# A change to a kernel

A Trainium2 kernel in Tile for eight cores. Each change is traced through the code before it is run; then its result is given, and at the end why.

## The inputs

From the reference program:

~~~python
D_MODEL = 1024
BATCH = 1
SEQ = 128
DEPTH = 1
DEC_BATCH = 1
DEC_SEQ = 1024
PAST_LEN = 128
GRID_W = 64
POS_BASE = 10000.0
D_SSD = 1024
SSD_HEAD_DIM = 64
SSD_HEADS = D_SSD // SSD_HEAD_DIM
SSD_GROUPS = 2
SSD_HPG = SSD_HEADS // SSD_GROUPS
SSD_STATE = 128
SSD_CONV = 3
SSD_CHUNK = 128
SSD_CONV_DIM = D_SSD + 2 * SSD_GROUPS * SSD_STATE
D_SGU = 1024
SGU_GROUPS = 8
SGU_GROUP_DIM = D_SGU // SGU_GROUPS
SGU_CHUNK = 128
D_FF = 4 * D_MODEL
D_IN_PROJ = D_SSD + SSD_CONV_DIM + 2 * SSD_HEADS + 2 * D_SGU + 2 * D_MODEL
DN_ALPHA = (2.0 * DEPTH) ** 0.25
DN_BETA = (8.0 * DEPTH) ** -0.25
EPS = 1e-5
kernel_name = 'hybrid_ssd_sgu_diffusion_step'
~~~

The reference program's inputs, by name, type and shape, before any split over the cores:

~~~text
x_prompt: bfloat16 [1, 128, 1024]
x_sample: bfloat16 [1, 1024, 1024]
state_ssd_fwd: bfloat16 [1, 1, 16, 64, 128]
state_ssd_bwd: bfloat16 [1, 1, 16, 64, 128]
c: bfloat16 [1, 1024]
c_ctx: bfloat16 [1024]
w_ada: bfloat16 [1, 1024, 6144]
b_ada: bfloat16 [1, 6144]
w_in: bfloat16 [1, 1024, 6688]
conv_w: bfloat16 [1, 3, 1536]
conv_b: bfloat16 [1, 1536]
dt_bias_fwd: bfloat16 [1, 16]
dt_bias_bwd: bfloat16 [1, 16]
a_log_fwd: bfloat16 [1, 16]
a_log_bwd: bfloat16 [1, 16]
d_skip: bfloat16 [1, 16]
ssd_norm_w: bfloat16 [1, 1024]
sgu_ln_g: bfloat16 [1, 1024]
sgu_ln_b: bfloat16 [1, 1024]
w_spatial: bfloat16 [1, 8, 128, 128]
b_spatial: bfloat16 [1, 8, 128]
w_proj_a: bfloat16 [1, 1024, 1024]
w_proj_b: bfloat16 [1, 1024, 1024]
w_out: bfloat16 [1, 1024, 1024]
ln1_g: bfloat16 [1, 1024]
ln1_b: bfloat16 [1, 1024]
w_ff1: bfloat16 [1, 1024, 4096]
w_ff2: bfloat16 [1, 4096, 1024]
ln2_g: bfloat16 [1, 1024]
ln2_b: bfloat16 [1, 1024]
~~~

## The kernel

This version passes the check below.

~~~python
import numpy as np
import ml_dtypes
import concourse.bass as bass
from concourse import mybir
BF = mybir.dt.bfloat16
F32 = mybir.dt.float32
AF = mybir.ActivationFunctionType
ALU = mybir.AluOpType
AX = mybir.AxisListType
GRP = [list(range(8))]
ds = bass.ds
ALPHA = float(2.0 ** 0.25)
EPS = 1e-5
T = 1152
NT = 144
HT = 72
SO = 1
PO = 1027
TW = 1156
def input_shard_spec():
    return {}
def _consts():
    c = np.zeros((128, 3 * 128 + 36 + 512), np.float32)
    c[:, 0:128] = np.eye(128)
    j = np.arange(128)
    c[:, 128:256] = (j[:, None] <= j[None, :])
    c[:, 256:384] = (j[:, None] >= j[None, :])
    for q in range(108):
        c[q, 384 + q % 36] = -1.0
    m = np.where(c[:, 128:256] > 0, 0.0, -30000.0)
    c[:, 420:676] = np.concatenate([m, m], 1)
    c[:, 676:932] = np.concatenate([m.T, m.T], 1)
    q = 256
    omega = (1.0 / (10000.0 ** (np.arange(q, dtype=np.float32) / q))).astype(np.float32)
    r = np.arange(16, dtype=np.float32)[:, None] * omega
    col = np.arange(64, dtype=np.float32)[:, None] * omega
    p = np.zeros((80, 2048), np.float32)
    p[0:16, 0:512] = np.concatenate([np.sin(r), np.cos(r)], -1)
    p[16:80, 512:1024] = np.concatenate([np.sin(col), np.cos(col)], -1)
    t = np.arange(1024)
    p[t // 64, 1024 + t] = 1.0
    p[16 + t % 64, 1024 + t] = 1.0
    return c.astype(ml_dtypes.bfloat16), p.astype(ml_dtypes.bfloat16)
def kernel(tc, ins, outs):
    nc = tc.nc
    pe, act, dve, pool, sp = nc.tensor, nc.scalar, nc.vector, nc.gpsimd, nc.sync
    cst, post = _consts()
    cst_d = nc.inline_tensor(cst, name="cst_tab")
    pos_d = nc.inline_tensor(post, name="pos_tab")
    pid = nc.partition_id()
    from contextlib import ExitStack
    def mm(out, lhsT, rhs, start, stop, **kw):
        return pe.matmul(out, lhsT, rhs, start=start, stop=stop, **kw)
    def bc(ap, shape):
        return ap.to_broadcast(shape)
    win = ins["w_in"][0].rearrange("(k p) n -> p k n", p=128)
    wada = ins["w_ada"][0].rearrange("(k p) n -> p k n", p=128)
    SYNC = mybir.DependencyInfo(mybir.DependencyClass.Sync, mybir.DependencyReason.DATA)
    st = ExitStack()
    with st:
        P = st.enter_context(tc.tile_pool(name="P", bufs=1))
        PS = st.enter_context(tc.tile_pool(name="PS", bufs=8, space=bass.MemoryType.PSUM))
        W = st.enter_context(tc.tile_pool(name="W", bufs=4))
        X = st.enter_context(tc.tile_pool(name="X", bufs=1))
        cnt = [0]
        def sm(shape=(128, 512), dt=F32):
            cnt[0] += 1
            return PS.tile(list(shape), dt, name="sm%d" % cnt[0], tag="sm")
        def pt(name, shape, dt=BF, pool_=None, tag=None):
            return (pool_ or P).tile(list(shape), dt, name=name, tag=tag or name)
        mall1 = pt("mall1", [128, 8, 4], F32)
        mall2 = pt("mall2", [128, 8, 8], F32)
        strecv = pt("strecv", [128, 8, 18], F32)
        bcr = pt("bcr", [128, 8, 288])
        sa = pt("sa", [128, 8, 288])
        ra = pt("ra", [128, 8, 288])
        sb = pt("sb", [128, 8, 288])
        rb = pt("rb", [128, 8, 288])
        hsend = pt("hsend", [128, 256])
        hr = pt("hr", [128, 8, 256])
        cst_ = ExitStack()
        cc = cst_.enter_context(
            tc.collective(
                replica_groups=GRP,
                shared_outs=[mall1[:], mall2[:], strecv[:], bcr[:], ra[:], rb[:], hr[:]],
                sems=7,
            )
        )
        sems = list(cc.sems)
        def gather(i, out, in_, pat="R p f -> S p R f"):
            inc = cc.remote_dma_broadcast_einops(out, in_, remote_sem=sems[i], repeat=pat)
            cc.wait_inc(sems[i], inc, acquire=[out])
        def a2a(i, out, in_):
            inc = cc.remote_dma_broadcast_einops(out, in_, remote_sem=sems[i], rearrange="R p S f -> S p R f")
            cc.wait_inc(sems[i], inc, acquire=[out])
        A = tc.tile_pool(name="A", bufs=1)
        a = A.__enter__()
        queue = []
        def bulk(out, in_):
            d = sp.dma_start(out=out, in_=in_)
            if len(queue) >= 3:
                tc.add_manual_dep(d.ins, queue[-3].ins.name, SYNC, reason="few loads in flight")
            queue.append(d)
        man = ExitStack()
        ET = mybir.EngineType
        man.enter_context(tc.manual_schedule(engines={ET.PE, ET.Activation, ET.DVE, ET.Pool}))
        cs = pt("cs", [128, 932])
        crow = pt("crow", [16, 128])
        act.dma_start(out=cs[:, 0:420], in_=cst_d[:, 0:420])
        act.dma_start(out=crow[0:8, :], in_=ins["c_ctx"].rearrange("(k p) -> k p", p=128))
        act.dma_start(out=crow[8:16, :], in_=ins["c"][0].rearrange("(k p) -> k p", p=128))
        algf = pt("algf", [128, 32], BF)
        for i, n in enumerate(["fwd", "bwd"]):
            act.dma_start(out=algf[:, 16 * i : 16 * i + 16], in_=bc(ins["a_log_" + n][:, :], [128, 16]))
        ada = W.tile([128, 8, 1024], BF, name="ada", tag="w")
        bulk(ada[:, :, 0:256], wada[:, :, ds(pid * 256, 256)])
        pos = pt("pos", [80, 2048], BF, a, tag="Hb")
        bulk(pos[:], pos_d[:])
        bada = pt("bada", [1, 768], BF)
        pool.dma_start(out=bada[:, 0:256], in_=ins["b_ada"][:, ds(pid * 256, 256)])
        xraw = pt("xraw", [128, 9, 1024], BF, X, tag="S4")
        xsv = ins["x_sample"][0].rearrange("(c p) f -> p c f", p=128)
        bulk(xraw[:, 8, :], ins["x_prompt"][0])
        for i in range(4):
            bulk(xraw[:, 2 * i : 2 * i + 2, :], xsv[:, 2 * i : 2 * i + 2, :])
        wblk = {}
        offs = {"x": pid * 128 + 1024, "u": pid * 128 + 2592, "z": pid * 128, "ga": pid * 128 + 4640, "gb": pid * 128 + 5664}
        def ldblk(n):
            wblk[n] = pt("w_" + n, [128, 8, 128], BF, a)
            bulk(wblk[n][:], win[:, :, ds(offs[n], 128)])
        ldblk("x")
        wC = pt("wC", [128, 8, 256], BF, a, tag="xst")
        bulk(ada[:, :, 768:1024], win[:, :, 2048:2304])
        bulk(wC[:], win[:, :, 2304:2560])
        wv = pt("wv", [128, 8, 132], BF, a)
        bulk(wv[:, :, 0:128], win[:, :, ds(pid * 128 + 3616, 128)])
        bulk(wv[:, :, 128:130], win[:, :, ds(pid * 2 + 2560, 2)])
        bulk(wv[:, :, 130:132], win[:, :, ds(pid * 2 + 2576, 2)])
        ldblk("u")
        bulk(ada[:, :, 256:768], wada[:, :, ds(pid * 512 + 2048, 512)])
        ldblk("z")
        xown = pt("xown", [128, 1024], BF, a, tag="zs")
        bulk(xown[:], ins["x_sample"][0, ds(pid * 128, 128), :])
        xownp = pt("xownp", [16, 1024], BF, a, tag="G")
        bulk(xownp[:], ins["x_prompt"][0, ds(pid * 16, 16), :])
        pown = pt("pown", [80, 128], BF, a)
        bulk(pown[:], pos_d[:, ds(1024 + pid * 128, 128)])
        ldblk("ga")
        ldblk("gb")
        sp.dma_start(out=cs[:, 420:932], in_=cst_d[:, 420:932])
        h0 = pt("h0", [128, 2, 128], BF, a)
        for i, n in enumerate(["fwd", "bwd"]):
            sp.dma_start(out=h0[:, i, :], in_=ins["state_ssd_" + n][0, 0][ds(pid * 2, 2)].rearrange("h p n -> (h p) n"))
        wsp = pt("wsp", [128, 128], BF)
        sp.dma_start(out=wsp[:], in_=ins["w_spatial"][0, ds(pid, 1)].squeeze(0))
        bln = pt("bln", [128, 128], BF)
        sp.dma_start(out=bln[:], in_=bc(ins["sgu_ln_b"][:, ds(pid * 128, 128)], [128, 128]))
        bsp = pt("bsp", [1, 128], BF)
        sp.dma_start(out=bsp[:], in_=ins["b_spatial"][0, ds(pid, 1), :])
        R2 = pt("R2", [40, 128], BF)
        for i, n in enumerate(["ssd_norm_w", "ln1_g", "ln1_b", "ln2_g", "ln2_b"]):
            sp.dma_start(out=R2[8 * i : 8 * i + 8, :], in_=ins[n][0].rearrange("(k p) -> k p", p=128))
        l2 = pt("l2", [HT, 2, 1024], BF)
        for i, n in enumerate(["ln2_g", "ln2_b"]):
            sp.dma_start(out=l2[:, i, :], in_=bc(ins[n][:, :], [HT, 1024]))
        def wload(t, src):
            for i in range(4):
                bulk(t[:, 2 * i : 2 * i + 2, :], src[:, 2 * i : 2 * i + 2, :])
            return t
        wi = [0]
        def wslot(src):
            wi[0] += 1
            return wload(W.tile([128, 8, 1024], BF, name="wsl%d" % wi[0], tag="w"), src)
        kv = lambda ap: ap.rearrange("(k p) n -> p k n", p=128)
        f1v = kv(ins["w_ff1"][0])
        f2v = ins["w_ff2"][0].rearrange("(s k p) n -> s p k n", p=128, k=8)
        f1c = lambda i: f1v[:, :, 1024 * i : 1024 * i + 1024]
        w_pb = wslot(kv(ins["w_proj_b"][0]))
        w_pa = wslot(kv(ins["w_proj_a"][0]))
        w_o = wslot(kv(ins["w_out"][0]))
        w_f1 = [wslot(f1c(0))]
        w_f1.append(wload(X.tile([128, 8, 1024], BF, name="wf11", tag="S4"), f1c(1)))
        ident = cs[:, 0:128]
        U, L, S = cs[:, 128:256], cs[:, 256:384], cs[0:108, 384:420]
        U32 = pt("U32", [128, 128], F32)
        L32 = pt("L32", [128, 128], F32)
        O32 = pt("O32", [128, 128], F32)
        oD = pt("oD", [128, 128], BF)
        ones1 = pt("ones1", [1, 128], BF)
        warm = a.tile([128, 512], BF, name="warm", tag="yt", bufs=2)
        dve.memset(warm[:], 0.0)
        dve.memset(ones1[:], 1.0)
        dve.memset(O32[:], 1.0)
        dve.memset(oD[:], 1.0 / 1024)
        mhalf = pt("mhalf", [128, 9], F32)
        dve.memset(mhalf[:], -0.5)
        hT = pt("hT", [128, 8, TW], BF, X, tag="S5")
        pool.memset(hT[:, :, 0:1], 0.0)
        pool.memset(hT[:, :, 1025:1027], 0.0)
        pool.memset(hT[:, :, 1155:1156], 0.0)
        def warmup(n):
            ps = sm()
            for i in range(n):
                mm(ps[:], warm[:, 0:128], warm[:], True, True)
        warmup(6)
        psc = sm((128, 16))
        mm(psc[:], crow[:], ident[0:16, 0:16], True, True)
        sc = pt("sc", [128, 2, 8], BF)
        act.activation(out=sc[:].rearrange("p a k -> p (a k)"), in_=psc[:], func=AF.Silu)
        eaf = pt("eaf", [128, 32], F32)
        act.activation(out=eaf[:], in_=algf[:], func=AF.Exp)
        warmup(6)
        cols2 = []
        def modcols(i, c0, nb, all_):
            ps = sm((128, 16))
            for b in range(nb):
                o = c0 + 128 * b
                mm(ps[:, 2 * b : 2 * b + 2], bada[:, o : o + 128], ones1[:, 0:2], True, False)
                for k in range(8):
                    mm(ps[:, 2 * b : 2 * b + 2], ada[:, k, o : o + 128], sc[:, :, k], False, k == 7)
            col = pt("mcol%d" % i, [128, 2 * nb], F32)
            dve.tensor_copy(out=col[:], in_=ps[:, 0 : 2 * nb])
            if i == 0:
                gather(i, all_[:], col[:])
            else:
                cols2.append(col)
            return all_[:].rearrange("p r (b t) -> p (r b) t", t=2)
        mod1 = modcols(0, 0, 2, mall1)
        warmup(3)
        R = pt("R", [21, 128], BF)
        pool.dma_start(out=R[0:3, :], in_=ins["conv_w"][0][:, ds(pid * 128, 128)])
        pool.dma_start(out=R[15:16, :], in_=ins["conv_b"][:, ds(pid * 128, 128)])
        for t in range(3):
            pool.dma_start(out=R[3 + 4 * t : 7 + 4 * t, :], in_=ins["conv_w"][0][t, 1024:1536].rearrange("(q p) -> q p", p=128))
        pool.dma_start(out=R[16:20, :], in_=ins["conv_b"][0, 1024:1536].rearrange("(q p) -> q p", p=128))
        pool.dma_start(out=R[20:21, :], in_=ins["sgu_ln_g"][:, ds(pid * 128, 128)])
        dtb = pt("dtb", [128, 4], BF)
        for i, n in enumerate(["fwd", "bwd"]):
            pool.dma_start(out=dtb[:, 2 * i : 2 * i + 2], in_=bc(ins["dt_bias_" + n][:, ds(pid * 2, 2)], [128, 2]))
        dsk = pt("dsk", [128, 1], BF)
        for h in range(2):
            pool.dma_start(out=dsk[64 * h : 64 * h + 64, :], in_=bc(ins["d_skip"][:, ds(pid * 2 + h, 1)], [64, 1]))
        pool.dma_start(out=bada[:, 256:768], in_=ins["b_ada"][:, ds(2048 + pid * 512, 512)])
        PIECES = ((0, 512, SO), (512, 512, SO + 512), (1024, 128, PO))
        def block(w):
            bs = [sm() for _ in range(3)]
            for k in range(8):
                for b, (t0, n, o) in zip(bs, PIECES):
                    mm(b[:, 0:n], w[:, k, :], hT[:, k, o : o + n], k == 0, k == 7)
            return bs
        def piece(w, i):
            t0, n, o = PIECES[i]
            b = sm()
            for k in range(8):
                mm(b[:, 0:n], w[:, k, :], hT[:, k, o : o + n], k == 0, k == 7)
            return b
        pc = pt("pc", [128, 64], F32)
        sc1 = pt("sc1", [128, 8, 2], F32)
        dve.tensor_scalar(out=sc1[:], in0=mod1[:, 8:16, :], scalar1=1.0, scalar2=None, op0=ALU.add)
        tq = {}
        def xtr(h, k):
            b = tq[h, k] = sm()
            for c in range(4):
                mm(b[:, 128 * c : 128 * c + 128], xraw[:, 4 * h + c, 128 * k : 128 * k + 128], ident, c == 0, False, skip_group_check=True)
            mm(b[:], pos[:, 128 * k : 128 * k + 128], pos[:, 1024 + 512 * h : 1536 + 512 * h], False, True, skip_group_check=True)
        def modulate(on_act, o, n, src, k, t):
            if on_act:
                act.activation(out=hT[:, k, o : o + n], in_=src, func=AF.Identity, scale=sc1[:, k, t : t + 1], bias=mod1[:, k, t : t + 1])
            else:
                dve.tensor_scalar(out=hT[:, k, o : o + n], in0=src, scalar1=sc1[:, k, t : t + 1], scalar2=mod1[:, k, t : t + 1], op0=ALU.mult, op1=ALU.add)
        def x_block(i, k):
            t0, n, o = PIECES[i]
            mm(bx[i][:, 0:n], wblk["x"][:, k, :], hT[:, k, o : o + n], k == 0, k == 7)
        bp = [sm() for _ in range(2)]
        for k in range(8):
            mm(bp[k // 4][:, 128 * (k % 4) : 128 * (k % 4) + 128], xraw[:, 8, 128 * k : 128 * k + 128], ident, True, True)
        for k in range(6):
            xtr(0, k)
        for k in range(6, 8):
            modulate(k % 2, SO, 512, tq[0, k - 6][:], k - 6, 1)
            xtr(0, k)
        for k in range(2, 6):
            modulate(k % 2, SO, 512, tq[0, k][:], k, 1)
        for k in range(4):
            modulate(1, PO, 128, bp[0][:, 128 * k : 128 * k + 128], k, 0)
            modulate(0, PO, 128, bp[1][:, 128 * k : 128 * k + 128], k + 4, 0)
        bx = [sm()]
        for k in range(8):
            xtr(1, k)
            if k < 2:
                modulate(k % 2, SO, 512, tq[0, 6 + k][:], 6 + k, 1)
            if k > 1:
                x_block(0, k - 2)
            modulate(k % 2, SO + 512, 512, tq[1, k][:], k, 1)
        x_block(0, 6)
        x_block(0, 7)
        bx.append(sm())
        for k in range(8):
            x_block(1, k)
        psR = sm((128, 64))
        mm(psR[:, 0:21], R[:], ident[0:21, 0:21], True, True)
        dve.tensor_copy(out=pc[:, 0:21], in_=psR[:, 0:21])
        hown = pt("hown", [128, 8, 148], BF, a)
        dve.tensor_copy(out=hown[:, :, 0:130], in_=hT[:, :, ds(pid * 128, 130)])
        bx.append(piece(wblk["x"], 2))
        dve.tensor_copy(out=hown[:, :, 130:148], in_=hT[:, :, ds(pid * 16 + PO - 1, 18)])
        dve.tensor_copy(out=U32[:], in_=U)
        dve.tensor_copy(out=L32[:], in_=L)
        psb = []
        for half in range(2):
            ps = sm()
            for i in range(2):
                q = 2 * half + i
                for k in range(8):
                    mm(ps[:, 148 * i : 148 * i + 148], (ada[:, k, 768 + 128 * q : 896 + 128 * q] if q < 2 else wC[:, k, 128 * q - 256 : 128 * q - 128]), hown[:, k, :], k == 0, k == 7)
            psb.append(ps)
        cw = lambda b, t: pc[:, (t if b == 0 else 2 + 4 * t + b) : (t if b == 0 else 2 + 4 * t + b) + 1]
        cb = lambda b: pc[:, 15 + b : 16 + b]
        sgg = pc[:, 20:21]
        cv = pt("cv", [128, T], F32, a)
        xc = pt("xc", [128, T], BF, a)
        for b, (t0, n, o) in zip(bx, PIECES):
            act.activation(out=cv[:, t0 : t0 + n], in_=b[:, 0:n], func=AF.Identity, scale=cw(0, 1), bias=cb(0))
        def tap(lo, n, b, o, t):
            dve.scalar_tensor_tensor(out=cv[:, lo : lo + n], in0=b[:, o : o + n], scalar=cw(0, t), in1=cv[:, lo : lo + n], op0=ALU.mult, op1=ALU.add)
        bcsend = pt("bcsend", [128, 8, 288], BF, P, tag="sa")
        bcv = bcsend[:].rearrange("p (g s) (w x) -> p g s w x", g=2, w=2)
        tb = [a.tile([128, 146], F32, name="cvb%d" % q, tag="cvb", bufs=4) for q in range(4)]
        for q in range(4):
            o = 148 * (q % 2)
            act.activation(out=tb[q][:], in_=psb[q // 2][:, o + 1 : o + 147], func=AF.Identity, scale=cw(1 + q, 1), bias=cb(1 + q))
        for b, (t0, n, o) in zip(bx, PIECES):
            tap(t0 + 1, n - 1, b, 0, 0)
            tap(t0, n - 1, b, 1, 2)
        tap(512, 1, bx[0], 511, 0)
        tap(511, 1, bx[1], 0, 2)
        for q in range(4):
            o = 148 * (q % 2)
            for tp in (0, 2):
                dve.scalar_tensor_tensor(out=tb[q][:], in0=psb[q // 2][:, o + tp : o + tp + 146], scalar=cw(1 + q, tp), in1=tb[q][:], op0=ALU.mult, op1=ALU.add)
        for lo, hi in ((0, 512), (512, T)):
            act.activation(out=xc[:, lo:hi], in_=cv[:, lo:hi], func=AF.Silu)
        for q in range(4):
            s = a.tile([128, 146], BF, name="sil%d" % q, tag="sil", bufs=2)
            act.activation(out=s[:], in_=tb[q][:], func=AF.Silu)
            dve.tensor_copy(out=bcv[:, q % 2, :, q // 2, 0:128], in_=bc(s[:, 0:128].unsqueeze(1), [128, 4, 128]))
            dve.tensor_copy(out=bcv[:, q % 2, :, q // 2, 128:144], in_=bc(s[:, 130:146].unsqueeze(1), [128, 4, 16]))
        a2a(2, bcr[:], bcsend[:])
        xa = pt("xa", [128, 8, NT], BF)
        xah = xa[:].rearrange("p k (a x) -> p k a x", a=2)
        for g in range(2):
            b = sm()
            for k in range(4):
                f = slice(512 * g + 128 * k, 512 * g + 128 * k + 128)
                mm(b[:, 128 * k : 128 * k + 128], xown[:, f], ident, True, False, skip_group_check=True)
                mm(b[:, 128 * k : 128 * k + 128], pos[:, f], pown[:], False, True, skip_group_check=True)
            act.activation(out=xah[:, 4 * g : 4 * g + 4, :, 0:64], in_=b[:].rearrange("p (k a x) -> p k a x", k=4, a=2), func=AF.Copy, scale=ALPHA)
        b = sm()
        for k in range(8):
            mm(b[:, 16 * k : 16 * k + 16], xownp[:, 128 * k : 128 * k + 128], ident[0:16, 0:16], True, True)
        act.activation(out=xah[:, :, :, 64:72], in_=b[:, 0:128].rearrange("p (k a x) -> p k a x", k=8, a=2), func=AF.Copy, scale=ALPHA)
        groups = ((0, 4), (4, 4), (8, 1))
        xt = pt("xt", [128, 9, 128], BF, a, tag="hown")
        for c0, n in groups:
            ps = sm()
            for c in range(n):
                mm(ps[:, 128 * c : 128 * c + 128], xc[:, 128 * (c0 + c) : 128 * (c0 + c) + 128], ident, True, True)
            act.copy(out=xt[:, c0 : c0 + n].rearrange("p c n -> p (c n)"), in_=ps[:, 0 : 128 * n])
        v = pt("v", [128, 9, 128], BF, a)
        dtr = pt("dtr", [128, 2, 9, 2], F32, a)
        dtbf = pt("dtbf", [128, 4], F32)
        dve.tensor_copy(out=dtbf[:], in_=dtb[:])
        dsf = pt("dsf", [128, 1], F32)
        dve.tensor_copy(out=dsf[:], in_=dsk[:])
        vvs = []
        for g in range(3):
            b = sm()
            for i in range(3):
                c = 3 * g + i
                o = SO + 128 * c if c < 8 else PO
                for k in range(8):
                    mm(b[:, 132 * i : 132 * i + 132], hT[:, k, o : o + 128], wv[:, k, :], k == 0, k == 7)
            vv = b[:, 0:396].rearrange("p (c n) -> p c n", c=3)
            for d in range(2):
                dve.tensor_tensor(out=dtr[:, d, 3 * g : 3 * g + 3], in0=vv[:, :, 128 + 2 * d : 130 + 2 * d], in1=bc(dtbf[:, 2 * d : 2 * d + 2].unsqueeze(1), [128, 3, 2]), op=ALU.add)
            vvs.append(vv)
        f36 = lambda t: t[:].rearrange("p d c h -> p (d c h)")
        dt = pt("dt", [128, 2, 9, 2], F32, a)
        act.activation(out=f36(dt), in_=f36(dtr), func=AF.Softplus)
        xst = pt("xst", [128, 2, 9, 128], BF, a)
        xdt = pt("xdt", [128, 2, 9, 128], BF, a, tag="cv")
        Bt = pt("Bt", [128, 9, 128], BF, a)
        G = pt("G", [128, 9, 128], BF, a)
        def wx(eng, dst, wt, d, c0, n):
            eng.tensor_tensor(out=dst[:, d, c0 : c0 + n].rearrange("p c (h q) -> p c h q", h=2), in0=xt[:, c0 : c0 + n].rearrange("p c (h q) -> p c h q", h=2), in1=bc(wt[:, d, c0 : c0 + n].unsqueeze(3), [128, n, 2, 64]), op=ALU.mult)
        def decays(d, h):
            t = a.tile([128, 64, 8], F32, name="dcx%d%d" % (d, h), tag=(("dcx0", "dcx1"), ("w_x", "w_u"))[d][h])
            pool.tensor_copy(out=t[:], in_=bc(dec[:, d, h, :].unsqueeze(1), [128, 64, 8]))
            return t
        ea = pt("ea", [128, 4], F32)
        for d in range(2):
            dve.tensor_copy(out=ea[:, 2 * d : 2 * d + 2], in_=eaf[:, ds(pid * 2 + 16 * d, 2)])
        aa = pt("aa", [128, 2, 9, 2], F32, a)
        for d in range(2):
            dve.tensor_tensor(out=aa[:, d], in0=dt[:, d], in1=bc(ea[:, 2 * d : 2 * d + 2].unsqueeze(1), [128, 9, 2]), op=ALU.mult)
        Bp8 = pt("Bp8", [128, 2, 128], BF, a)
        for w in range(2):
            dve.tensor_copy(out=Bp8[:, w, :].rearrange("p (r t) -> p r t", r=8), in_=bcr[:, :, 144 * w + 128 : 144 * w + 144])
        Bf = lambda c: bcr[:, c, 0:128] if c < 8 else Bp8[:, 0, :]
        Cf = lambda c: bcr[:, c, 144:272] if c < 8 else Bp8[:, 1, :]
        for c0, n in groups:
            ps = sm()
            for c in range(n):
                mm(ps[:, 128 * c : 128 * c + 128], Bf(c0 + c), ident, True, True)
            dve.tensor_copy(out=Bt[:, c0 : c0 + n].rearrange("p c n -> p (c n)"), in_=ps[:, 0 : 128 * n])
        pn = sm((128, 512))
        mm(pn[:, 0:18], U32[:], aa[:, 0].rearrange("p c h -> p (c h)"), True, True)
        mm(pn[:, 18:36], L32[:], aa[:, 1].rearrange("p c h -> p (c h)"), True, True)
        mm(pn[:, 36:72], O32[:], f36(aa), True, True)
        nac = pt("nac", [128, 72], F32, a)
        dve.tensor_copy(out=nac[:], in_=pn[:, 0:72])
        n3 = pt("n3", [128, 108], BF, a)
        r1 = pt("r1", [128, 36], F32, a)
        dve.tensor_copy(out=n3[:, 0:36], in_=nac[:, 0:36])
        dve.tensor_tensor(out=r1[:], in0=nac[:, 0:36], in1=n3[:, 0:36], op=ALU.subtract)
        dve.tensor_copy(out=n3[:, 36:72], in_=r1[:])
        dve.tensor_tensor(out=n3[:, 72:108], in0=r1[:], in1=n3[:, 36:72], op=ALU.subtract)
        dec = pt("dec", [128, 2, 2, 8], F32, a)
        pool.memset(dec[:, :, :, 0:1], 0.0)
        act.activation(out=dec[:, 0, :, 1:8], in_=nac[:, 36:50].rearrange("p (c h) -> p h c", h=2), func=AF.Exp, scale=-1.0)
        act.activation(out=dec[:, 1, :, 1:8], in_=nac[:, 56:70].rearrange("p (c h) -> p h c", h=2)[:, :, ::-1], func=AF.Exp, scale=-1.0)
        de = pt("de", [128, 36], F32, a)
        dve.tensor_tensor(out=de[:], in0=nac[:, 0:36], in1=nac[:, 36:72], op=ALU.subtract)
        act.activation(out=de[:], in_=de[:], func=AF.Exp)
        wst = pt("wst", [128, 2, 9, 2], BF, a)
        dve.tensor_tensor(out=f36(wst), in0=f36(dt), in1=de[:], op=ALU.mult)
        for d in range(2):
            for c0, n in groups:
                wx(pool, xdt, dt, d, c0, n)
        for c0, n in groups:
            ps = sm()
            for c in range(n):
                mm(ps[:, 128 * c : 128 * c + 128], Bf(c0 + c), Cf(c0 + c), True, True)
            act.copy(out=G[:, c0 : c0 + n].rearrange("p c n -> p (c n)"), in_=ps[:, 0 : 128 * n])
        for g, vv in enumerate(vvs):
            act.activation(out=v[:, 3 * g : 3 * g + 3, :], in_=vv[:, :, 0:128], func=AF.Gelu)
        u = pt("u", [128, T], BF, a)
        for b, (t0, n, o) in zip(block(wblk["u"]), PIECES):
            act.activation(out=u[:, t0 : t0 + n], in_=b[:, 0:n], func=AF.Gelu)
        for d in range(2):
            for c0, n in groups:
                wx(dve, xst, wst, d, c0, n)
        n3T = pt("n3T", [108, 128], BF, a)
        j3T = pt("j3T", [108, 128], BF, a)
        p3 = sm((108, 128))
        mm(p3[:], n3[:], ident, True, True)
        dve.tensor_copy(out=n3T[:], in_=p3[:])
        dve.tensor_scalar(out=j3T[:], in0=p3[:], scalar1=-1.0, scalar2=None, op0=ALU.mult)
        vst = pt("vst", [128, 9, 6], F32, a)
        for c in range(9):
            dve.bn_stats(out=vst[:, c, :], in_=v[:, c, :])
        vmv = pt("vmv", [128, 9, 2], F32, a)
        for c in range(9):
            dve.bn_aggr(out=vmv[:, c, :], in_=vst[:, c, :])
        vsq = pt("vsq", [128, 9], F32, a)
        dve.tensor_tensor(out=vsq[:], in0=vmv[:, :, 0], in1=vmv[:, :, 0], op=ALU.mult)
        dve.tensor_tensor(out=vmv[:, :, 1], in0=vmv[:, :, 1], in1=vsq[:], op=ALU.add)
        mod2 = modcols(1, 256, 4, mall2)
        dcs = [decays(d, h) for d in range(2) for h in range(2)]
        gather(3, strecv[:], vmv[:].rearrange("p c s -> p (c s)"))
        gather(1, mall2[:], cols2[0][:])
        gv = [t[:, :, 144:288].rearrange("p s (a x) -> p s a x", a=2) for t in (sa, sb)]
        def gate(w, i):
            b = piece(wblk["gb" if w else "ga"], i)
            t0, m, o = PIECES[i]
            s0 = t0 // 128
            if m == 512:
                act.activation(out=gv[w][:, s0 : s0 + 4, :, 0:64], in_=b[:, 0:m].rearrange("p (s a x) -> p s a x", s=4, a=2), func=AF.Tanh, scale=0.5)
            else:
                act.activation(out=gv[w][:, :, :, 64:72], in_=b[:, 0:m].rearrange("p (s a x) -> p s a x", s=8, a=2), func=AF.Tanh, scale=0.5)
        S4 = S.rearrange("p (d c h) -> p d c h", d=2, c=9)
        pbt, EAt, Et = {}, {}, {}
        def pb_a(c):
            pb = pbt[c] = sm()
            for d in range(2):
                for h in range(2):
                    q = 2 * d + h
                    i = d * 18 + c * 2 + h
                    mm(pb[:, 128 * q : 128 * q + 128], bc(S[:, i : i + 1], [108, 128]), n3T[:], q == 0, False, skip_group_check=True)
            if c < 8:
                EA = EAt[c] = a.tile([128, 4, 128], BF, name="EA%d" % c, tag="EA", bufs=4)
                act.activation(out=EA[:].rearrange("p q i -> p (q i)"), in_=pb[:], func=AF.Exp)
        def pb_b(c):
            pb = pbt[c]
            mm(pb[:].rearrange("p (d h i) -> p d h i", d=2, h=2), j3T[:], bc(S4[:, :, c, :].unsqueeze(3), [108, 2, 2, 128]), False, False, skip_group_check=True)
            mm(pb[:], ident, cs[:, 420:932], False, True, skip_group_check=True)
            E = Et[c] = a.tile([128, 4, 128], BF, name="E%d" % c, tag="E", bufs=4)
            act.activation(out=E[:].rearrange("p q i -> p (q i)"), in_=pb[:], func=AF.Exp)
        def muls(c):
            if c < 8:
                (pool if c > 1 else dve).tensor_tensor(out=EAt[c][:], in0=EAt[c][:], in1=bc(Cf(c).unsqueeze(1), [128, 4, 128]), op=ALU.mult)
            dve.tensor_tensor(out=Et[c][:], in0=Et[c][:], in1=bc(G[:, c, :].unsqueeze(1), [128, 4, 128]), op=ALU.mult)
        pb_a(0)
        gate(1, 0)
        Hb = pt("HB", [128, 2, 2, 512], BF, a, tag="Hb")
        for d in range(2):
            for h in range(2):
                ss = sm()
                sv = ss[:].rearrange("p (e c) -> p e c", c=8)
                hq = slice(64 * h, 64 * h + 64)
                mm(sv[:, :, 0], h0[:, d, :], ident[:, hq], True, True)
                for s in range(7):
                    c = s if d == 0 else 7 - s
                    mm(sv[:, :, s + 1], Bt[:, c, :], xst[:, d, c, hq], True, True)
                dcx = dcs.pop(0) if dcs else decays(d, h)
                dve.tensor_tensor_scan(out=Hb[:, d, h, :], data0=dcx[:].rearrange("p e c -> p (e c)"), data1=ss[:], initial=0.0, op0=ALU.mult, op1=ALU.add)
        pb_a(1)
        pb_b(0)
        gate(1, 1)
        pb_b(1)
        gate(1, 2)
        Hv = Hb[:].rearrange("p d h (e c) -> p d h e c", c=8)
        def ydst(base, c0, n):
            t = base[:, :, 0:144].rearrange("p s (a x) -> p s a x", a=2)
            return t[:, c0 : c0 + n, :, 0:64] if n == 4 else t[:, :, :, 64:72]
        def ysrc(t, n):
            return t.rearrange("p (s a x) -> p s a x", s=4 if n == 4 else 8, a=2)
        zs = pt("zs", [128, T], BF, a)
        def z_piece(i):
            t0, n, o = PIECES[i]
            b = piece(wblk["z"], i)
            act.activation(out=zs[:, t0 : t0 + n], in_=b[:, 0:n], func=AF.Tanh, scale=0.5)
            dve.scalar_tensor_tensor(out=zs[:, t0 : t0 + n], in0=zs[:, t0 : t0 + n], scalar=1.0, in1=b[:, 0:n], op0=ALU.add, op1=ALU.mult)
        pys = {}
        def y_c(c):
            if c % 4 == 0:
                pys[c // 4] = sm()
            py = pys[c // 4]
            steps = 4 if c < 8 else 2
            for si in range(steps):
                d = si % 2
                for h in range(2):
                    o = py[64 * h : 64 * h + 64, 128 * (c % 4) : 128 * (c % 4) + 128]
                    hq = slice(64 * h, 64 * h + 64)
                    if si < 2:
                        mm(o, xdt[:, d, c, hq], Et[c][:, 2 * d + h, :], si == 0, si == steps - 1)
                    else:
                        mm(o, Hv[:, d, h, :, c if d == 0 else 7 - c], EAt[c][:, 2 * d + h, :], False, si == steps - 1)
            if c in (3, 7, 8):
                c0, n = groups[(3, 7, 8).index(c)]
                yt = a.tile([128, 512], BF, name="yt%d" % c0, tag="yt", bufs=2)
                w = 128 * n
                dve.scalar_tensor_tensor(out=yt[:, 0:w], in0=xc[:, 128 * c0 : 128 * c0 + w], scalar=dsf[:], in1=py[:, 0:w], op0=ALU.mult, op1=ALU.add)
                dve.tensor_tensor(out=ydst(sa, c0, n), in0=ysrc(yt[:, 0:w], n), in1=ysrc(zs[:, 128 * c0 : 128 * c0 + w], n), op=ALU.mult)
        def sgu_stats():
            mv = pt("mv", [128, 18], F32, a)
            dve.tensor_reduce(out=mv[:], in_=strecv[:].rearrange("p r c -> p c r"), axis=AX.X, op=ALU.add)
            dve.tensor_scalar(out=mv[:], in0=mv[:], scalar1=0.125, scalar2=None, op0=ALU.mult)
            var = pt("var", [128, 9], F32, a)
            dve.tensor_tensor(out=var[:], in0=mv[:, 0:18:2], in1=mv[:, 0:18:2], op=ALU.mult)
            dve.tensor_tensor(out=var[:], in0=mv[:, 1:18:2], in1=var[:], op=ALU.subtract)
            dve.tensor_scalar(out=var[:], in0=var[:], scalar1=0.0, scalar2=EPS, op0=ALU.max, op1=ALU.add)
            pool.tensor_tensor(out=var[:], in0=var[:], in1=mhalf[:], op=ALU.pow)
            nmr = pt("nmr", [128, 9], F32, a)
            dve.scalar_tensor_tensor(out=nmr[:], in0=mv[:, 0:18:2], scalar=-1.0, in1=var[:], op0=ALU.mult, op1=ALU.mult)
            vn = pt("vn", [128, 9, 128], BF, a, tag="vq")
            ps = sm()
            mm(ps[:, 0:128], wsp[:], ident, True, True)
            WT = pt("WT", [128, 128], BF)
            act.copy(out=WT[:], in_=ps[:, 0:128])
            mm(ps[:, 128:256], bln[:], WT[:], True, False)
            mm(ps[:, 128:256], ones1[:], bsp[:], False, True)
            Tm = pt("Tm", [128, 128], F32)
            act.copy(out=Tm[:], in_=ps[:, 128:256])
            return vn, nmr, var, WT, Tm
        def normalise(g):
            for c in range(3 * g, 3 * g + 3):
                act.activation(out=vn[:, c, :], in_=v[:, c, :], func=AF.Identity, scale=var[:, c : c + 1], bias=nmr[:, c : c + 1])
        def sgu(c0, n):
            ps = sm()
            for c in range(n):
                mm(ps[:, 128 * c : 128 * c + 128], vn[:, c0 + c, :], WT[:], True, True)
            sg = a.tile([128, 512], BF, name="sg%d" % c0, tag="yt", bufs=2)
            w = 128 * n
            dve.scalar_tensor_tensor(out=sg[:, 0:w].rearrange("p (c i) -> p c i", c=n), in0=ps[:, 0:w].rearrange("p (c i) -> p c i", c=n), scalar=sgg, in1=bc(Tm[:].unsqueeze(1), [128, n, 128]), op0=ALU.mult, op1=ALU.add)
            dve.tensor_tensor(out=ydst(sb, c0, n), in0=ysrc(sg[:, 0:w], n), in1=ysrc(u[:, 128 * c0 : 128 * c0 + w], n), op=ALU.mult)
        for c in range(9):
            if c > 1:
                pb_b(c)
            if c + 2 < 9:
                pb_a(c + 2)
            muls(c)
            if c:
                y_c(c - 1)
            if c < 3:
                z_piece(c)
            if 4 <= c <= 6:
                gate(0, c - 4)
            if c == 0:
                vn, nmr, var, WT, Tm = sgu_stats()
            if 1 <= c <= 3:
                normalise(c - 1)
            if 3 <= c <= 5:
                sgu(*groups[c - 3])
            if c == 5:
                a2a(6, rb[:], sb[:])
        y_c(8)
        a2a(5, ra[:], sa[:])
        ps = sm()
        for d in range(2):
            mm(ps[:, 128 * d : 128 * d + 128], xst[:, d, 8, :], Bt[:, 8, :], True, True)
        act.copy(out=hsend[:], in_=ps[:, 0:256])
        gather(4, hr[:], hsend[:])
        psR = sm((128, 64))
        mm(psR[:, 0:40], R2[:], ident[0:40, 0:40], True, True)
        dve.tensor_copy(out=pc[:, 21:61], in_=psR[:, 0:40])
        nw, l1g, l1b = (pc[:, 21 + 8 * i : 29 + 8 * i] for i in range(3))
        man.close()
        cst_.close()
        A.__exit__(None, None, None)
        w_f1.append(wload(X.tile([128, 8, 1024], BF, name="wf12", tag="S5"), f1c(2)))
        Bp = st.enter_context(tc.tile_pool(name="Bp", bufs=1, reuse_waits="tile"))
        w_f1.append(wload(Bp.tile([128, 8, 1024], BF, name="wf13", tag="wf13"), f1c(3)))
        w_f2 = [wslot(f2v[i]) for i in range(4)]
        def bt(name, shape, dt=BF, tag=None, bufs=1):
            return Bp.tile(list(shape), dt, name=name, tag=tag or name, bufs=bufs)
        H8 = [128, 8, HT]
        def expand(name, src):
            t = bt(name, H8, BF)
            pool.tensor_copy(out=t[:, :, 0:64], in_=bc(src[:, :, 1:2], [128, 8, 64]))
            pool.tensor_copy(out=t[:, :, 64:72], in_=bc(src[:, :, 0:1], [128, 8, 8]))
            return t
        s2 = pt("s2", [128, 8, 2], F32)
        t2 = pt("t2", [128, 8, 2], F32)
        dve.tensor_scalar(out=s2[:], in0=mod2[:, 16:24, :], scalar1=1.0, scalar2=None, op0=ALU.add)
        dve.tensor_tensor(out=t2[:], in0=s2[:], in1=bc(l1b.unsqueeze(2), [128, 8, 2]), op=ALU.mult)
        dve.tensor_tensor(out=t2[:], in0=t2[:], in1=mod2[:, 8:16, :], op=ALU.add)
        dve.tensor_tensor(out=s2[:], in0=s2[:], in1=bc(l1g.unsqueeze(2), [128, 8, 2]), op=ALU.mult)
        ag = pt("ag", [128, 16], F32)
        dve.tensor_scalar(out=ag[:], in0=pc[:, 29:45], scalar1=ALPHA, scalar2=None, op0=ALU.mult)
        gt1 = expand("gt1", mod2[:, 0:8, :])
        gt2 = expand("gt2", mod2[:, 24:32, :])
        def half(t, w, i, k=None):
            o = 144 * w + HT * i
            return t[:, :, o : o + HT] if k is None else t[:, k, o : o + HT]
        def dense(w, rhs):
            bs = [sm(), sm()]
            for f in range(8):
                o = HT * (f % 4)
                for k in range(8):
                    mm(bs[f // 4][:, o : o + HT], w[:, k, 128 * f : 128 * f + 128], rhs(k), k == 0, k == 7)
            return [(b[:, 0 : 4 * HT].rearrange("p (f t) -> p f t", f=4), slice(4 * j, 4 * j + 4)) for j, b in enumerate(bs)]
        m2t = pt("m2t", [128, 2, 8, HT], F32, tag="bcr")
        gbh = rb[:, :, 144:288]
        dve.tensor_scalar(out=gbh, in0=gbh, scalar1=0.5, scalar2=0.5, op0=ALU.mult, op1=ALU.add)
        def proj_b(i):
            for pv, fs in dense(w_pb, lambda k: half(rb, 0, i, k)):
                dve.tensor_tensor(out=m2t[:, i, fs, :], in0=pv, in1=half(rb, 1, i)[:, fs, :], op=ALU.mult)
        proj_b(0)
        proj_b(1)
        ysq = bt("ysq", [128, 8, NT], BF, tag="sq", bufs=2)
        dve.tensor_tensor(out=ysq[:], in0=ra[:, :, 0:144], in1=ra[:, :, 0:144], op=ALU.mult)
        ps = sm()
        for k in range(8):
            mm(ps[:, 0:NT], oD[:], ysq[:, k, :], k == 0, k == 7)
        rs = bt("rs", [128, NT], F32)
        dve.tensor_scalar(out=rs[:], in0=ps[:, 0:NT], scalar1=4 * EPS, scalar2=None, op0=ALU.add)
        act.activation(out=rs[:], in_=rs[:], func=AF.Sqrt, scale=4.0)
        dve.reciprocal(out=rs[:], in_=rs[:])
        yn = bt("yn", [128, 8, NT], BF, tag="ff1")
        for i in range(2):
            pool.tensor_tensor(out=half(yn, 0, i), in0=half(ra, 0, i), in1=bc(nw.unsqueeze(2), H8), op=ALU.mult)
        gars = bt("gars", [128, 8, NT], BF)
        dve.scalar_tensor_tensor(out=gars[:], in0=ra[:, :, 144:288], scalar=1.0, in1=bc(rs[:].unsqueeze(1), [128, 8, NT]), op0=ALU.add, op1=ALU.mult)
        mg = bt("mg", [128, 8, NT])
        def proj_a(i):
            m1 = bt("m1%d" % i, H8, F32, tag="tm", bufs=2)
            for pv, fs in dense(w_pa, lambda k: half(yn, 0, i, k)):
                dve.tensor_tensor(out=m1[:, fs, :], in0=pv, in1=half(gars, 0, i)[:, fs, :], op=ALU.mult)
                dve.tensor_tensor(out=half(mg, 0, i)[:, fs, :], in0=m1[:, fs, :], in1=m2t[:, i, fs, :], op=ALU.add)
        def resid(outs_, gt, res, xp, i, sq=None):
            tmp = bt("tm%s" % cnt[0], H8, F32, tag="tm", bufs=2)
            for pv, fs in outs_:
                dve.tensor_tensor(out=tmp[:, fs, :], in0=pv, in1=gt[:, fs, :], op=ALU.mult)
                dve.tensor_tensor(out=half(xp, 0, i)[:, fs, :], in0=tmp[:, fs, :], in1=half(res, 0, i)[:, fs, :], op=ALU.add)
                if sq is not None:
                    act.activation(out=sq[:, fs, :], in_=half(xp, 0, i)[:, fs, :], func=AF.Square)
        x1 = bt("x1", [128, 8, NT])
        h2 = bt("h2", [128, 8, NT])
        x1a = bt("x1a", [128, 8, NT])
        t2x = expand("t2x", t2)
        s2x = expand("s2x", s2)
        def ln1(i):
            sq = bt("lsq%d" % i, H8, BF, tag="sq", bufs=2)
            resid(dense(w_o, lambda k: half(mg, 0, i, k)), gt1, xa, x1, i, sq)
            ps = sm()
            for k in range(8):
                mm(ps[:, 0:HT], oD[:], half(x1, 0, i, k), k == 0, k == 7)
            for k in range(8):
                mm(ps[:, HT : 2 * HT], oD[:], sq[:, k, :], k == 0, k == 7)
            mn = bt("mn%d" % i, [128, HT], BF)
            vr = bt("vr%d" % i, [128, HT], F32)
            act.copy(out=mn[:], in_=ps[:, 0:HT])
            m2_ = bt("mq%d" % i, [128, HT], F32)
            act.activation(out=m2_[:], in_=ps[:, 0:HT], func=AF.Square)
            dve.tensor_tensor(out=vr[:], in0=ps[:, HT : 2 * HT], in1=m2_[:], op=ALU.subtract)
            dve.tensor_scalar(out=vr[:], in0=vr[:], scalar1=0.0, scalar2=EPS, op0=ALU.max, op1=ALU.add)
            rb = bt("rb%d" % i, [128, HT], F32)
            act.activation(out=vr[:], in_=vr[:], func=AF.Sqrt)
            dve.reciprocal(out=rb[:], in_=vr[:])
            xh = bt("xh%d" % i, H8, BF)
            dve.tensor_tensor(out=xh[:], in0=half(x1, 0, i), in1=bc(mn[:].unsqueeze(1), H8), op=ALU.subtract)
            dve.tensor_tensor(out=xh[:], in0=xh[:], in1=bc(rb[:].unsqueeze(1), H8), op=ALU.mult)
            t = bt("ht%d" % i, H8, BF, tag="ht")
            dve.tensor_tensor(out=t[:], in0=xh[:], in1=s2x[:], op=ALU.mult)
            dve.tensor_tensor(out=half(h2, 0, i), in0=t[:], in1=t2x[:], op=ALU.add)
            for k in range(8):
                pool.tensor_scalar(out=half(x1a, 0, i, k), in0=xh[:, k, :], scalar1=ag[:, k : k + 1], scalar2=ag[:, 8 + k : 9 + k], op0=ALU.mult, op1=ALU.add)
        proj_a(0)
        ln1(0)
        proj_a(1)
        ln1(1)
        ff = [bt("ff%d" % i, [128, 32, HT]) for i in range(2)]
        def ff1(s, i):
            for pv, fs in dense(w_f1[s], lambda k: half(h2, 0, i, k)):
                rl = bt("rl%d" % cnt[0], [128, 4, HT], BF, tag="rl", bufs=3)
                act.activation(out=rl[:], in_=pv, func=AF.Relu)
                dve.tensor_tensor(out=ff[i][:, 8 * s + fs.start : 8 * s + fs.stop, :], in0=rl[:], in1=rl[:], op=ALU.mult)
        def ff2(i):
            bs = [sm(), sm()]
            steps = [(s, k, f) for s in range(3) for k in range(8) for f in range(8)]
            steps += [(3, k, f) for g in range(2) for k in range(8) for f in range(4 * g, 4 * g + 4)]
            for s, k, f in steps:
                o = HT * (f % 4)
                mm(bs[f // 4][:, o : o + HT], w_f2[s][:, k, 128 * f : 128 * f + 128], ff[i][:, 8 * s + k, :],
                   s == 0 and k == 0 and f % 4 == 0, s == 3 and k == 7, skip_group_check=True)
            return [(b[:, 0 : 4 * HT].rearrange("p (f t) -> p f t", f=4), slice(4 * j, 4 * j + 4)) for j, b in enumerate(bs)]
        x2 = bt("x2", [128, 8, NT], BF, tag="mg")
        fin = [bt("fin%d" % i, [HT, 2, 512], BF, tag=("gars", "gbh")[i]) for i in range(2)]
        def out_half(i):
            resid(ff2(i), gt2, x1a, x2, i)
            bs = []
            stt = bt("stt%d" % i, [HT, 2, 6], F32)
            for j in range(2):
                ps = sm()
                for k in range(4):
                    mm(ps[0:HT, 128 * k : 128 * k + 128], half(x2, 0, i, 4 * j + k), ident, True, True)
                dve.bn_stats(out=stt[:, j, :], in_=ps[0:HT, :])
                bs.append(ps)
            mvr = bt("mvr%d" % i, [HT, 2], F32)
            dve.bn_aggr(out=mvr[:], in_=stt[:].rearrange("p j s -> p (j s)"))
            r = bt("r%d" % i, [HT, 1], F32)
            dve.tensor_scalar(out=r[:], in0=mvr[:, 1:2], scalar1=EPS, scalar2=None, op0=ALU.add)
            act.activation(out=r[:], in_=r[:], func=AF.Sqrt)
            dve.reciprocal(out=r[:], in_=r[:])
            nmr2 = bt("nmr2%d" % i, [HT, 1], F32)
            dve.scalar_tensor_tensor(out=nmr2[:], in0=mvr[:, 0:1], scalar=-1.0, in1=r[:], op0=ALU.mult, op1=ALU.mult)
            t = bt("ft%d" % i, [HT, 2, 512], BF)
            dve.tensor_scalar(out=t[:, 0], in0=bs[0][0:HT, :], scalar1=mvr[:, 0:1], scalar2=r[:], op0=ALU.subtract, op1=ALU.mult)
            act.activation(out=t[:, 1], in_=bs[1][0:HT, :], func=AF.Identity, scale=r[:], bias=nmr2[:])
            for j in range(2):
                c = slice(512 * j, 512 * j + 512)
                dve.tensor_tensor(out=t[:, j], in0=t[:, j], in1=l2[:, 0, c], op=ALU.mult)
                dve.tensor_tensor(out=fin[i][:, j], in0=t[:, j], in1=l2[:, 1, c], op=ALU.add)
                gather(2 * i + j, xr[i][:, j], fin[i][:, j])
            for j in range(2):
                c = slice(512 * j, 512 * j + 512)
                sp.dma_start(out=ov[i][:, :, c], in_=xr[i][0:64, j])
                sp.dma_start(out=op[i][:, :, c], in_=xr[i][64:72, j])
        ff1(0, 0)
        ff1(1, 0)
        ff1(0, 1)
        ff1(1, 1)
        for s in (2, 3):
            for i in range(2):
                ff1(s, i)
        for d in range(2):
            sp.dma_start(out=outs[2 + d][0, 0].rearrange("(r h) p n -> (h p) r n", h=2), in_=hr[:, :, 128 * d : 128 * d + 128])
        xr = [X.tile([HT, 2, 8, 512], BF, name="xr%d" % i, tag="S%d" % (4 + i)) for i in range(2)]
        ov = outs[1][0].rearrange("(r a p) f -> a p r f", a=2, p=64)
        op = outs[0][0].rearrange("(r a p) f -> a p r f", a=2, p=8)
        with tc.collective(replica_groups=GRP, shared_outs=[xr[0][:], xr[1][:]], sems=4) as cc:
            sems = list(cc.sems)
            for i in range(2):
                out_half(i)
~~~

## The check

Each version is built for the chip and then run in the instruction-level simulator with its race detector on. The run must end, and the outputs must be finite and agree with the reference within bounds. A version can fail by a data race, a semaphore race, a deadlock, NaN or inf, wrong values, a read of memory that it has not written, or a refusal by the build. The simulator fills memory that was never written with NaN and refuses most reads of bytes that still belong to an earlier tile. Tile gives a tile its slot at its first write; tiles of one tag take their slots in the order in which the code first writes them, while other ready work may be reordered; a deadlock over slots is found when the kernel is built.

## Change 1, to the kernel above

~~~diff
--- before.py
+++ after.py
@@ -141,7 +141,7 @@
         ldblk("z")
         xown = pt("xown", [128, 1024], BF, a, tag="zs")
         bulk(xown[:], ins["x_sample"][0, ds(pid * 128, 128), :])
-        xownp = pt("xownp", [16, 1024], BF, a, tag="G")
+        xownp = pt("xownp", [16, 1024], BF, a, tag="vq")
         bulk(xownp[:], ins["x_prompt"][0, ds(pid * 16, 16), :])
         pown = pt("pown", [80, 128], BF, a)
         bulk(pown[:], pos_d[:, ds(1024 + pid * 128, 128)])
@@ -314,6 +314,15 @@
                 for k in range(8):
                     mm(ps[:, 148 * i : 148 * i + 148], (ada[:, k, 768 + 128 * q : 896 + 128 * q] if q < 2 else wC[:, k, 128 * q - 256 : 128 * q - 128]), hown[:, k, :], k == 0, k == 7)
             psb.append(ps)
+        vvs = []
+        for g in range(3):
+            b = sm()
+            for i in range(3):
+                c = 3 * g + i
+                o = SO + 128 * c if c < 8 else PO
+                for k in range(8):
+                    mm(b[:, 132 * i : 132 * i + 132], hT[:, k, o : o + 128], wv[:, k, :], k == 0, k == 7)
+            vvs.append(b[:, 0:396].rearrange("p (c n) -> p c n", c=3))
         cw = lambda b, t: pc[:, (t if b == 0 else 2 + 4 * t + b) : (t if b == 0 else 2 + 4 * t + b) + 1]
         cb = lambda b: pc[:, 15 + b : 16 + b]
         sgg = pc[:, 20:21]
@@ -346,19 +355,18 @@
             dve.tensor_copy(out=bcv[:, q % 2, :, q // 2, 0:128], in_=bc(s[:, 0:128].unsqueeze(1), [128, 4, 128]))
             dve.tensor_copy(out=bcv[:, q % 2, :, q // 2, 128:144], in_=bc(s[:, 130:146].unsqueeze(1), [128, 4, 16]))
         a2a(2, bcr[:], bcsend[:])
-        xa = pt("xa", [128, 8, NT], BF)
-        xah = xa[:].rearrange("p k (a x) -> p k a x", a=2)
-        for g in range(2):
-            b = sm()
-            for k in range(4):
-                f = slice(512 * g + 128 * k, 512 * g + 128 * k + 128)
-                mm(b[:, 128 * k : 128 * k + 128], xown[:, f], ident, True, False, skip_group_check=True)
-                mm(b[:, 128 * k : 128 * k + 128], pos[:, f], pown[:], False, True, skip_group_check=True)
-            act.activation(out=xah[:, 4 * g : 4 * g + 4, :, 0:64], in_=b[:].rearrange("p (k a x) -> p k a x", k=4, a=2), func=AF.Copy, scale=ALPHA)
-        b = sm()
-        for k in range(8):
-            mm(b[:, 16 * k : 16 * k + 16], xownp[:, 128 * k : 128 * k + 128], ident[0:16, 0:16], True, True)
-        act.activation(out=xah[:, :, :, 64:72], in_=b[:, 0:128].rearrange("p (k a x) -> p k a x", k=8, a=2), func=AF.Copy, scale=ALPHA)
+        v = pt("v", [128, 9, 128], BF, a)
+        dtr = pt("dtr", [128, 2, 9, 2], F32, a)
+        dtbf = pt("dtbf", [128, 4], F32)
+        dve.tensor_copy(out=dtbf[:], in_=dtb[:])
+        dsf = pt("dsf", [128, 1], F32)
+        dve.tensor_copy(out=dsf[:], in_=dsk[:])
+        for g, vv in enumerate(vvs):
+            for d in range(2):
+                dve.tensor_tensor(out=dtr[:, d, 3 * g : 3 * g + 3], in0=vv[:, :, 128 + 2 * d : 130 + 2 * d], in1=bc(dtbf[:, 2 * d : 2 * d + 2].unsqueeze(1), [128, 3, 2]), op=ALU.add)
+        f36 = lambda t: t[:].rearrange("p d c h -> p (d c h)")
+        dt = pt("dt", [128, 2, 9, 2], F32, a)
+        act.activation(out=f36(dt), in_=f36(dtr), func=AF.Softplus)
         groups = ((0, 4), (4, 4), (8, 1))
         xt = pt("xt", [128, 9, 128], BF, a, tag="hown")
         for c0, n in groups:
@@ -366,27 +374,7 @@
             for c in range(n):
                 mm(ps[:, 128 * c : 128 * c + 128], xc[:, 128 * (c0 + c) : 128 * (c0 + c) + 128], ident, True, True)
             act.copy(out=xt[:, c0 : c0 + n].rearrange("p c n -> p (c n)"), in_=ps[:, 0 : 128 * n])
-        v = pt("v", [128, 9, 128], BF, a)
-        dtr = pt("dtr", [128, 2, 9, 2], F32, a)
-        dtbf = pt("dtbf", [128, 4], F32)
-        dve.tensor_copy(out=dtbf[:], in_=dtb[:])
-        dsf = pt("dsf", [128, 1], F32)
-        dve.tensor_copy(out=dsf[:], in_=dsk[:])
-        vvs = []
-        for g in range(3):
-            b = sm()
-            for i in range(3):
-                c = 3 * g + i
-                o = SO + 128 * c if c < 8 else PO
-                for k in range(8):
-                    mm(b[:, 132 * i : 132 * i + 132], hT[:, k, o : o + 128], wv[:, k, :], k == 0, k == 7)
-            vv = b[:, 0:396].rearrange("p (c n) -> p c n", c=3)
-            for d in range(2):
-                dve.tensor_tensor(out=dtr[:, d, 3 * g : 3 * g + 3], in0=vv[:, :, 128 + 2 * d : 130 + 2 * d], in1=bc(dtbf[:, 2 * d : 2 * d + 2].unsqueeze(1), [128, 3, 2]), op=ALU.add)
-            vvs.append(vv)
-        f36 = lambda t: t[:].rearrange("p d c h -> p (d c h)")
-        dt = pt("dt", [128, 2, 9, 2], F32, a)
-        act.activation(out=f36(dt), in_=f36(dtr), func=AF.Softplus)
+        ub = block(wblk["u"])
         xst = pt("xst", [128, 2, 9, 128], BF, a)
         xdt = pt("xdt", [128, 2, 9, 128], BF, a, tag="cv")
         Bt = pt("Bt", [128, 9, 128], BF, a)
@@ -408,11 +396,6 @@
             dve.tensor_copy(out=Bp8[:, w, :].rearrange("p (r t) -> p r t", r=8), in_=bcr[:, :, 144 * w + 128 : 144 * w + 144])
         Bf = lambda c: bcr[:, c, 0:128] if c < 8 else Bp8[:, 0, :]
         Cf = lambda c: bcr[:, c, 144:272] if c < 8 else Bp8[:, 1, :]
-        for c0, n in groups:
-            ps = sm()
-            for c in range(n):
-                mm(ps[:, 128 * c : 128 * c + 128], Bf(c0 + c), ident, True, True)
-            dve.tensor_copy(out=Bt[:, c0 : c0 + n].rearrange("p c n -> p (c n)"), in_=ps[:, 0 : 128 * n])
         pn = sm((128, 512))
         mm(pn[:, 0:18], U32[:], aa[:, 0].rearrange("p c h -> p (c h)"), True, True)
         mm(pn[:, 18:36], L32[:], aa[:, 1].rearrange("p c h -> p (c h)"), True, True)
@@ -434,6 +417,11 @@
         act.activation(out=de[:], in_=de[:], func=AF.Exp)
         wst = pt("wst", [128, 2, 9, 2], BF, a)
         dve.tensor_tensor(out=f36(wst), in0=f36(dt), in1=de[:], op=ALU.mult)
+        for c0, n in groups:
+            ps = sm()
+            for c in range(n):
+                mm(ps[:, 128 * c : 128 * c + 128], Bf(c0 + c), ident, True, True)
+            act.copy(out=Bt[:, c0 : c0 + n].rearrange("p c n -> p (c n)"), in_=ps[:, 0 : 128 * n])
         for d in range(2):
             for c0, n in groups:
                 wx(pool, xdt, dt, d, c0, n)
@@ -445,7 +433,7 @@
         for g, vv in enumerate(vvs):
             act.activation(out=v[:, 3 * g : 3 * g + 3, :], in_=vv[:, :, 0:128], func=AF.Gelu)
         u = pt("u", [128, T], BF, a)
-        for b, (t0, n, o) in zip(block(wblk["u"]), PIECES):
+        for b, (t0, n, o) in zip(ub, PIECES):
             act.activation(out=u[:, t0 : t0 + n], in_=b[:, 0:n], func=AF.Gelu)
         for d in range(2):
             for c0, n in groups:
@@ -466,6 +454,19 @@
         dve.tensor_tensor(out=vsq[:], in0=vmv[:, :, 0], in1=vmv[:, :, 0], op=ALU.mult)
         dve.tensor_tensor(out=vmv[:, :, 1], in0=vmv[:, :, 1], in1=vsq[:], op=ALU.add)
         mod2 = modcols(1, 256, 4, mall2)
+        xa = pt("xa", [128, 8, NT], BF)
+        xah = xa[:].rearrange("p k (a x) -> p k a x", a=2)
+        for g in range(2):
+            b = sm()
+            for k in range(4):
+                f = slice(512 * g + 128 * k, 512 * g + 128 * k + 128)
+                mm(b[:, 128 * k : 128 * k + 128], xown[:, f], ident, True, False, skip_group_check=True)
+                mm(b[:, 128 * k : 128 * k + 128], pos[:, f], pown[:], False, True, skip_group_check=True)
+            act.activation(out=xah[:, 4 * g : 4 * g + 4, :, 0:64], in_=b[:].rearrange("p (k a x) -> p k a x", k=4, a=2), func=AF.Copy, scale=ALPHA)
+        b = sm()
+        for k in range(8):
+            mm(b[:, 16 * k : 16 * k + 16], xownp[:, 128 * k : 128 * k + 128], ident[0:16, 0:16], True, True)
+        act.activation(out=xah[:, :, :, 64:72], in_=b[:, 0:128].rearrange("p (k a x) -> p k a x", k=8, a=2), func=AF.Copy, scale=ALPHA)
         dcs = [decays(d, h) for d in range(2) for h in range(2)]
         gather(3, strecv[:], vmv[:].rearrange("p c s -> p (c s)"))
         gather(1, mall2[:], cols2[0][:])
~~~

### Trace

1. Hunks in order.
 - `xownp` changes tag from "G" to "vq" in pool A.
 - The nine wv projections (three "sm" banks, `vvs`) move up, directly after `psb`.
 - The `xa` block leaves its place after `a2a(2, ...)`; v, dtr, dtbf, dsf, the dtr adds, `f36` and Softplus take that place.
 - The old v/dtr block after xt goes; `ub = block(wblk["u"])` takes three "sm" banks there.
 - The Bt block moves below `wst`, with its copy on ScalarE instead of VectorE.
 - The Gelu of u reads `ub`.
 - The `xa` block returns after `mod2`, before `decays`.

2. Tag "vq". Users: xownp, 1024*2 = 2048 bytes per partition, and vn, 9*128*2 = 2304. The slot stays 2304 bytes; "G" keeps 2304 for G, so space does not grow. xownp is written first, by the load; vn is first written in `normalise(0)` at c == 1. The last read of xownp is `mm(b[:, 16 * k ...], xownp...)`, now after mod2 but still earlier on the PE than c == 1. The old tag would have put G's write ahead of that read; the new tag avoids it.

3. The other operands of the late `xa` block. xown shares "zs" with zs, first written by `z_piece(0)` in the loop. pos shares "Hb" with HB, first written by the scan after `gate(1, 0)`. pown has its own tag. All three are read before their successors. xa is first read by `resid` in ln1, long after the ACT copies. No stale read.

4. Does the early vvs deadlock over banks? PE order: psR, bx[2], two psb, vv0 to vv2. Held across: 3 bx + 2 psb = 5; three vvs make 8. psR may be a ninth, so one vv may have to wait for `dve.tensor_copy(out=pc[:, 0:21], in_=psR...)`. That copy precedes the taps on DVE and needs only the transpose of R; it ends. bx and psb are released by the ACT Identity calls and the DVE taps, neither needing vvs. Thus 8 suffice.

5. Are vvs' operands there? hT's pieces are all modulated before `piece(wblk["x"], 2)`, and wv is loaded on SP before u and the slots that can stall. Each 132-column group finishes before the next start flag in its bank, so clearing bits does no harm. The dtr adds read one PSUM input plus SBUF dtbf, written just above.

6. Next banks: xt takes three, waiting for xc, which follows the taps; bx and psb are then draining. `act.copy` frees the xt banks. ub takes three. Now vvs and ub hold 6 until the Gelus, leaving 2.

7. Do pn, three Bt and three G banks pass through 2? pn is freed by `nac` on DVE. That copy waits for aa (Softplus) and Bp8 (bcr), neither waiting on a later PE instruction. Bt0 takes the other bank, Bt1 takes pn's, Bt2 takes Bt0's after its copy. ACT order: dec exps, de exp, Bt copies, G copies, Gelu v, Gelu u. Each G bank gets a slot from a copy already earlier on ACT. This needs any free bank to serve. With strict rotation the old code would already hang: after vvs, seven banks bring G's second onto vv0, whose Gelu follows G's copies on ACT. That version passes, so free banks serve.

8. Is ACT blocked before the Bt copies? de's Exp waits for DVE's subtract, which follows nac. wst on DVE waits for that Exp, then DVE proceeds. There is no circle. After Gelu v and Gelu u, all six return; p3, mod2 and the three xa banks have room.

9. Does Bt on ScalarE suit the hardware? It reads PSUM and writes bf16 SBUF; the Trainium skill's PSUM page lets ScalarE read PSUM. Readers of Bt (scan matmuls, hsend) come after.

10. w_u must be loaded before ub and its slot reused only by `dcx11`; the decays remain later. xt on "hown" follows psb's reads. The wsl4 load still waits for ada's mod2 reads; every load needed earlier is ahead of it on SP.

11. Semaphores: order stays a2a 2, gathers 3 and 1; indices are unchanged. Names `groups`, `f36`, `ub`, `vvs` are defined before use.

12. Riskiest access: the two-bank passage while vvs and ub hold six, closed by nac and the ACT copies standing before the Gelus. No fault found; a pass is forecast.

Verdict before the run: it passes the check (chance of passing: 90 in 100).

### Result

The version passed the check.

## Why change 1 passed

A near version deadlocked:

~~~text
concourse.bass_interp.DeadlockException: Deadlock detected!
Tile G_684 (needed by I-741, InstTensorCopy from kernel.py::432) is waiting for a slot of tag 'G' (without tag= or offset=, a tile's tag is its name) of pool 'A' (bufs=1); all of that tag's slots are held by xownp_167.
Tile sm45_748 (needed by I-749, InstMatmult from kernel.py::53) is waiting for a slot of tag 'sm' of pool 'PS' (bufs=8); all of that tag's slots are held by sm30_499, sm31_524, sm32_549, sm36_654, sm37_655, sm38_656, sm43_736, sm44_742.
[cut]
~~~

From that version to this one:

~~~diff
--- before.py
+++ after.py
@@ -142,5 +142,5 @@
         xown = pt("xown", [128, 1024], BF, a, tag="zs")
         bulk(xown[:], ins["x_sample"][0, ds(pid * 128, 128), :])
-        xownp = pt("xownp", [16, 1024], BF, a, tag="G")
+        xownp = pt("xownp", [16, 1024], BF, a, tag="vq")
         bulk(xownp[:], ins["x_prompt"][0, ds(pid * 16, 16), :])
         pown = pt("pown", [80, 128], BF, a)
~~~

The place most easily broken is the third G bank, `mm(ps[:, 128 * c : 128 * c + 128], Bf(c0 + c), Cf(c0 + c), True, True)`. `vvs` and `ub` hold six of the eight "sm" banks until the Gelus, so pn, Bt and G must pass through two. They pass because `nac` frees pn's bank and the `act.copy` of Bt and G free theirs: `nac` is on DVE and waits for no Gelu, and the copies stand before the Gelus on ACT.

The G copies also need the G tile's slot. With `tag="G"` that slot (bufs=1) holds xownp, whose last read, `mm(b[:, 16 * k : 16 * k + 16], xownp...)`, now follows mod2 on the PE. The message shows the circle: G_684, needed by I-741, waits for xownp_167; sm45 waits for a bank. By count sm30 to sm32 are `vvs`, sm36 to sm38 `ub`, sm43 and sm44 the first two G banks: all eight. The copy waits for the xownp read, the PE cannot reach it without sm45, and the Gelus stand behind the copy.

`tag="vq"` breaks it: the slot's next tile, vn, is first written in `normalise(0)`, after that read. Before the change, the xa block preceded the G copies. The deciding rule is that a slot is taken at first write, as the section on the check says, and held until the tile's last use, read or write, is done; the message, with xownp_167 still holding the slot, agrees with it.

On a chip. No chip run of this version is shown, and a pass in the simulator leaves that open.

The trace in hindsight. The forecast was right. Step 2 decided it: it named vn's late first write and said "The old tag would have put G's write ahead of that read". It did not follow that into a circle with the banks; step 7's two-bank passage supplies the other half. The recounted numbers hold: xownp 2048 bytes, vn 2304, six banks held, two left. Step 7 inferred free-bank choice from the passing kernel; the message supports it, listing sm30 to sm32 still held while sm39 to sm42 are already released.

To carry over. When a block that reads a tile in a shared bufs=1 tag is moved later, check that the tag's next tile is first written after that read; if it is not, check that the engine making the read need not first wait for anything, such as data, a slot or PSUM banks, which that write, or work behind it, would make or free.
